# A change to a kernel

A Trainium2 kernel in raw Bass. Each change is traced through the code before it is run; then its result is given, and at the end why.

## The inputs

From the reference program:

~~~python
D_MODEL = 1024
BATCH = 1
SEQ = 512
DEPTH = 1
DEC_BATCH = 1
DEC_SEQ = 64
PAST_LEN = 128
CHUNK = 64
Q_BLOCK = 128
ROPE_THETA = 500000.0
EPS = 1e-6
H_A = 8
Q_LORA = 384
KV_LORA = 256
QK_NOPE = 64
QK_ROPE = 32
V_A = 128
MLA_SCALE = 1.0 / math.sqrt(QK_NOPE + QK_ROPE)
H_B = 8
D_B = 64
V_B = 2 * D_B
ROT_B = D_B // 4
DIFF_SCALE = 1.0 / math.sqrt(D_B)
N_GROUPS = 4
EXP_PER_GROUP = 8
N_EXPERTS = N_GROUPS * EXP_PER_GROUP
TOP_K_IN_GROUP = 2
D_EXPERT = 256
D_PLE = 256
IN_SIZES = (Q_LORA, KV_LORA, QK_ROPE, H_B * 2 * D_B, H_B * 2 * D_B, H_B * V_B, D_MODEL, D_MODEL)
IN_COLS = sum(IN_SIZES)
IN_OFFSETS = tuple(sum(IN_SIZES[:i + 1]) for i in range(len(IN_SIZES) - 1))
kernel_name = 'hybrid_mla_diffattn_hmoe_stream_step'
~~~

The reference program's inputs, by name, type and shape:

~~~text
x_prompt: float32 [1, 512, 1024]
x_sample: float32 [1, 64, 1024]
p_prompt: float32 [1, 1, 512, 256]
p_sample: float32 [1, 1, 64, 256]
cache_mla_ckv: float32 [1, 1, 128, 256]
cache_mla_krope: float32 [1, 1, 128, 32]
cache_diff_k: float32 [1, 1, 128, 8, 2, 64]
cache_diff_v: float32 [1, 1, 128, 8, 128]
g_mix: float32 [1, 1024]
w_in: float32 [1, 1024, 5792]
g_q_lat: float32 [1, 384]
w_uq: float32 [1, 384, 768]
g_kv_lat: float32 [1, 256]
w_uk: float32 [1, 256, 512]
w_uv: float32 [1, 256, 1024]
g_mla_qn: float32 [1, 64]
g_mla_qr: float32 [1, 32]
g_mla_kn: float32 [1, 64]
g_mla_kr: float32 [1, 32]
g_diff_q: float32 [1, 64]
g_diff_k: float32 [1, 64]
lambda_q1: float32 [1, 64]
lambda_k1: float32 [1, 64]
lambda_q2: float32 [1, 64]
lambda_k2: float32 [1, 64]
g_diff_sub: float32 [1, 128]
w_out: float32 [1, 1024, 1024]
g_ffn: float32 [1, 1024]
w_router_grp: float32 [1, 1024, 4]
b_router_grp: float32 [1, 4]
w_router_exp: float32 [1, 1024, 32]
b_router_exp: float32 [1, 32]
w_exp_in: float32 [1, 32, 1024, 512]
w_exp_out: float32 [1, 32, 256, 1024]
g_ple: float32 [1, 1024]
w_ple_gate: float32 [1, 1024, 1024]
w_ple_proj: float32 [1, 256, 1024]
~~~

## The kernel

This version passes the check below. Parts that the changes do not touch are left out, as marked.

~~~python
import math
from contextlib import ExitStack
import numpy as np
import concourse.bass as bass
from concourse import mybir
F32 = mybir.dt.float32
F32R = mybir.dt.float32r
I32 = mybir.dt.int32
U32 = mybir.dt.uint32
ACT = mybir.ActivationFunctionType
ALU = mybir.AluOpType
AX = mybir.AxisListType
P = 128
D = 1024
SEQ, DEC, PAST = 512, 64, 128
CHUNK = 64
PT = SEQ // P
TILES = PT + 1
ROWS = [P] * PT + [DEC]
# ... lines 20 to 25 left out
QL, KVL, NOPE, RD = 384, 256, 64, 32
# ... lines 27 to 29 left out
VB = 128
# ... lines 31 to 33 left out
NG, EPG = 4, 8
NE = NG * EPG
DE = 256
# ... lines 37 to 44 left out
class Item:
    def __init__(self, name, kind, src, col, width, kt, tiles, lhs, split, half=0):
        self.name, self.kind, self.src, self.col, self.width = name, kind, src, col, width
        self.kt, self.tiles, self.lhs, self.split, self.half = kt, tiles, lhs, split, half
def plan():
    columns, at = {}, 0
# ... lines 51 to 62 left out
    uv = [Item("uv", "store", "w_uv", 512 * half, 512, 2, TILES + 1, "ckv", False, half) for half in range(2)]
    latent = [Item("uk", "norm", "w_uk", 0, 512, 2, TILES + 1, "ckv", False), uv[0], uq[0], uv[1], uq[1]]
    out = [Item("out", "residual", "w_out", 512 * half, 512, 8, TILES, "act", True, half) for half in range(2)]
    return first, latent, out
def number(keys):
    return {k: i for i, k in enumerate(keys)}
def trunk(nc, a, o):
    first, latent, outp = plan()
    phases = [first, latent, outp]
    items = [c for ph in phases for c in ph]
    start = {id(ph): sum(len(x) for x in phases[:i]) for i, ph in enumerate(phases)}
    out0, out1 = start[id(outp)], start[id(outp)] + 1
    TILE_ORDER = [0, 3, 4, 2, 1]
    OUT_ORDER = [PT] + list(range(PT))
    def order(i):
        return TILE_ORDER if i == out0 else OUT_ORDER if i == out1 else range(items[i].tiles)
    units = number([(i, t) for i, c in enumerate(items) for t in order(i)])
    granules = number([(i, g) for i, c in enumerate(items) if c.split for g in range(c.kt // 2)])
    normed = number([(i, t) for i, c in enumerate(items) if c.kind == "norm" for t in range(c.tiles)])
    normitems = number([i for i, c in enumerate(items) if c.kind == "norm"])
    RAW, RING = 3, 2
# ... lines 84 to 92 stand in the diff
    CHUNKS = EG // 2
    LAG = {"b": 3, "a": 4}
    NORM_AT = {3 * t + 4: t for t in range(TILES)}
    TURN_AT = {3 * t + 6: t for t in range(TILES)}
    LAST_ORDER = [TILES - 1] + list(range(TILES - 1))
    TURN_IN = {1: (0, 1), 2: (2, 3), 3: (PT,)}
    PROJ_SPLIT = 10
    def subs(i):
        c = items[i]
        return 2 if c.name == "uk" else 1 if c.kind == "norm" else 0
    tgroups = [("x", t, s) for t in range(TILES) for s in range(2)]
    tgroups += [("cache_k", 0, 0), ("cache_k", 0, 1), ("cache_ckv", 0, 0)]
    tgroups += [(i, t, s) for i in range(len(first)) for t in range(items[i].tiles) for s in range(subs(i))]
    tgroups += [("attn_b", n, 0) for n in range(H * TILES)]
    last_uq = len(first) + len(latent) - 1
    tgroups += [(i, t, s) for i in range(len(first), last_uq) for t in range(items[i].tiles) for s in range(subs(i))]
    for n in range(H * TILES + LAG["a"]):
        tgroups += [("attn_a", n - LAG["a"], 0)] if n >= LAG["a"] else []
        tgroups += [(last_uq, TURN_AT[n], 0)] if n in TURN_AT else []
    tgroups += [("merged", t, s) for t in TILE_ORDER for s in range(2)]
    tgroups += [("hn", t, s) for t in range(TILES) for s in range(2)]
    tg = number(tgroups)
    with ExitStack() as ctx:
        def sb(name, shape, dt=F32, c=ctx):
            return c.enter_context(nc.sbuf_tensor(name, shape, dt))
        def sem(name):
            return ctx.enter_context(nc.semaphore(name))
        def dram(name, shape, dt=F32):
            return nc.dram_tensor(name, shape, dt, kind="Internal").ap()
        acc = ctx.enter_context(nc.psum_tensor("acc", [P, 6, 512], F32))
        tp = ctx.enter_context(nc.psum_tensor("tp", [P, 2, 512], F32))
# ... lines 124 to 126 left out
        ident = sb("ident", [P, P])
        small = sb("small", [P, 512])
        weights = ExitStack()
        raw = sb("raw", [P, RAW, 2, 512], c=weights)
# ... lines 131 to 171 left out
        w_uk = sb("w_uk", [P, 2, 512], c=inner)
        w_uv = sb("w_uv", [P, 2, 1024], c=inner)
        pr = sb("pr", [P, 3, 2, 512], c=inner)
        prT = sb("prT", [P, 2, 4, P], c=inner)
        inner.close()
        halves2 = ExitStack()
        lhi2 = sb("lhi2", [P, TILES, 8, P], F32R, c=halves2)
        llo2 = sb("llo2", [P, TILES, 8, P], F32R, c=halves2)
        halves2.close()
        early.close()
        h = sb("h", [P, TILES, D])
        src_row = sb("src_row", [P, PAIRS + 2], I32)
        dst_row = sb("dst_row", [P, PAIRS], I32)
        gate_of = sb("gate_of", [P, PAIRS])
        expert_of = sb("expert_of", [1, 2 * PAIRS + 2], I32)
        n_blocks = sb("n_blocks", [1, 2], I32)
        row_in = sb("row_in", [P, 1], I32)
        row_out = sb("row_out", [P, 1], I32)
        gate_in = sb("gate_in", [P, 1])
        xg = sb("xg", [P, 2, D])
        xT = sb("xT", [P, 8, P])
# ... lines 193 to 202 stand in the diff
        token = sb("token", [P, TILES, 3], c=route)
        before = sb("before", [P, P], c=route)
# ... lines 205 to 211 stand in the diff
        wp_hi = sb("wp_hi", [P, 8, D], F32R)
        proj = ExitStack()
        wj_raw = sb("wj_raw", [P, 2, D], c=proj)
        proj.close()
        wj_lo = sb("wj_lo", [P, 2, D], F32R)
        wj_hi = sb("wj_hi", [P, 2, D], F32R)
        plo = sb("plo", [P, PT * DP + 2 * DEC], F32R)
        ye = [zs[:, 2 * j:2 * j + 2, :].rearrange("p a n -> p (a n)") for j in range(2)]
        def h_half(lo, u):
            return h_halves[:, 2 * (u % 2) + lo, :].rearrange("p (k r) -> p k r", r=P)
        hT = raw[:, 0:2, :, :].rearrange("p b a n -> p (b a n)").rearrange("p (b k r) -> p b k r", b=2, r=P)
        xn = raw[:, 2, :, :].rearrange("p a n -> p (a n)")
        big = xg[:, :, :].rearrange("p b n -> p (b n)")
        square_junk = rt[:, 2560:3584]
        ysum = raw_e[:, SPARE:SPARE + 8, :].rearrange("p (b j) n -> p b j n", b=4)
        def p_half(lo, t):
            if not lo:
                return phi[:, t, :, 0:ROWS[t]]
            return plo[:, DP * t:DP * t + 2 * ROWS[t]].rearrange("p (k r) -> p k r", k=2)
        def ptok(t):
            return sq[:, 0:DP] if t == PT else zs[:, 4 + t // 2, DP * (t % 2):DP * (t % 2) + DP]
        def pj(t):
            return raw_e[:, t, :] if t < PT else xT[:, :, :].rearrange("p k r -> p (k r)")
# ... lines 235 to 246 left out
        ld_raw = [sem(f"ld_raw{s}") for s in range(RAW)]
# ... lines 248 to 366 left out
        ds = bass.ds
# ... lines 368 to 374 left out
            sem("logits_done"), sem("grp_shift"), sem("grp_exp"), sem("exp2_in"), sem("exp2_out"))
        hot_done, rank_done, plan_in, plan_done, routed = (
            sem("hot_done"), sem("rank_done"), sem("plan_in"), sem("plan_done"), sem("routed"))
        ld_e = [sem(f"ld_e{j}") for j in range(SLOTS_E)]
        ld_xg = [sem(f"ld_xg{j}") for j in range(2)]
        used_e, t_e, xa_e, xd_e = sem("used_e"), sem("t_e"), sem("xa_e"), sem("xd_e")
        silu_e, g_e, tg_e, gt_e = sem("silu_e"), sem("g_e"), sem("tg_e"), sem("gt_e")
        ya_e, yd_e = sem("ya_e"), sem("yd_e")
        sent_e = [sem(f"sent_e{j}") for j in range(2)]
        ld_m, ld_xm, sent_m, gate_m, own_m, in_m = (sem("ld_m"), sem("ld_xm"), sem("sent_m"), sem("gate_m"),
                                                    sem("own_m"), sem("in_m"))
        left_e = sem("left_e")
        sp_steps = sem("sp_steps")
        pool_steps = sem("pool_steps")
        moe_done = sem("moe_done")
        y_added, f_sq, f_rstd, ld_p = sem("y_added"), sem("f_sq"), sem("f_rstd"), sem("ld_p")
        ld_wp, ld_wj, hi_p, lo_p = sem("ld_wp"), sem("ld_wj"), sem("hi_p"), sem("lo_p")
        hi_j, lo_j, p_hi = sem("hi_j"), sem("lo_j"), sem("p_hi")
        p_turned, p_copied, pj_done, pj_act, pj_dve = (sem("p_turned"), sem("p_copied"), sem("pj_done"),
                                                       sem("pj_act"), sem("pj_dve"))
# ... lines 395 to 420 stand in the diff
                    with eng.If(i * 2 < n):
                        pair(i)
        def late_sync(sp):
            def store_rows(idx):
                t = OUT_ORDER[idx]
                sp.wait_ge(hn_done, idx + 1)
# ... lines 427 to 443 stand in the diff
            for k in range(2):
                gate_weights(k)
            sp.wait_ge(hn_sent, 16 * TILES)
            gate_weights(2)
            sp.dma_start(wj_raw[:, :, :], a["w_ple_proj"].rearrange("(k p) n -> p k n", p=P)).then_inc(ld_wj, 16)
            sp.dma_start(gcol_ple, a["g_ple"].rearrange("(k p) -> p k", p=P),
                         allow_slow_non_contiguous=True).then_inc(ld_wp, 16)
            sp.wait_ge(routed, 1)
# ... lines 452 to 467 stand in the diff
                if u >= 4:
                    sp.wait_ge(f_sq, u - 3)
                sp.dma_start(ysum[0:ROWS[t], u % 4, :, :],
                             y_rows.rearrange("(j n) d -> n j d", j=2)[t * P:t * P + ROWS[t], :, :]
                             ).then_inc(ld_rows[u % 4], 16)
            for u, t in enumerate(LAST_ORDER):
                dst = o["y_p"][t * P:t * P + P, :] if t < PT else o["y_s"]
                for half in range(2):
                    cols = slice(512 * half, 512 * half + 512)
                    sp.wait_ge(h_final, 2 * u + half + 1)
                    sp.dma_start(dst[:, cols], h[0:ROWS[t], t, cols]).then_inc(st_y, 16)
            sp.wait_ge(st_y, 16 * 2 * TILES)
        def late_tensor(pe, turn):
            pe.wait_ge(hot_done, 1)
            pe.wait_ge(ones_set, 1)
            ranks = acc[:, 5, 0:(TILES + 1) * NE].rearrange("p (t e) -> p t e", e=NE)
            mm = pe.matmul(ranks, before[:, :], R["hot"][:, :, :], start=True, stop=False)
            for u in range(TILES):
                left = TILES - u
                mm = pe.matmul(ranks[:, u + 1:, :], ones[:, :],
                               R["hot"][:, u, :].unsqueeze(1).broadcast_to([P, left, NE]), start=False,
                               stop=(u == TILES - 1))
            mm.then_inc(rank_done, 1)
            for n in range(2 * TILES):
                if n % TILES == 0:
                    pe.wait_ge(plan_in, n // TILES + 1)
                mm = pe.matmul(acc[:, 0, 0:3 * PAIRS], R["in_block"][:, n, :], R["what"][:, n, :], start=(n == 0),
                               stop=(n == 2 * TILES - 1))
            mm.then_inc(plan_done, 1)
            pe.wait_ge(routed, 1)
# ... lines 498 to 537 stand in the diff
                if i >= 2:
                    pe.wait_ge(ya_e, i - 1)
                    pe.wait_ge(yd_e, i - 1)
                outputs(slots_of(i), i % 2, weights_of(i))
            pe.wait_ge(ld_xg[0], 16)
            turn_tokens(0)
            for i in range(FIXED):
                slots, weights = slots_of(i), weights_of(i)
                pe.wait_ge(xa_e, i + 1)
                pe.wait_ge(xd_e, i + 1)
                if i in TURN_IN:
                    if i == 1:
                        pe.wait_ge(ld_p, 16 * TILES)
                    for n, t in enumerate(TURN_IN[i]):
                        for k in range(2):
                            at = DP * n + P * k
                            tr = pe.transpose(tp[:, 0, at:at + ROWS[t]], ptok(t)[0:ROWS[t], P * k:P * k + P],
                                              ident[0:ROWS[t], 0:ROWS[t]])
                    tr.then_inc(p_turned, 1)
                hidden(slots, weights)
                if i in TURN_IN:
                    pe.wait_ge(p_copied, i)
                if i + 1 < FIXED:
                    pe.wait_ge(ld_xg[(i + 1) % 2], 16 * ((i + 1) // 2 + 1))
                    turn_tokens((i + 1) % 2)
                if i < FIXED - 1:
                    pe.wait_ge(g_e, i + 1)
                    turn_hidden()
                if i == FIXED - 2:
                    continue
                if i == FIXED - 1:
                    finish_pair(i - 1)
                    pe.wait_ge(g_e, i + 1)
                    turn_hidden()
                finish_pair(i)
            n = pe.value_load(n_blocks[0:1, 0:1], min_val=1, max_val=NBLK)
            def pair(i):
                pe.wait_ge(ld_xm, i * 16 - 16 * (FIXED - 1))
                turn_tokens(0)
# ... lines 577 to 589 stand in the diff
            pe.wait_ge(yd_e, FIXED)
            for t in range(TILES):
                for half in range(2):
                    if t >= 2:
                        pe.wait_ge(pj_dve if half else pj_act, t - 1)
                    for k in range(2):
                        for x, w in ((0, 0), (0, 1), (1, 0)):
                            mm = pe.matmul(acc[0:ROWS[t], 4 * (t % 2) + half, :], p_half(x, t)[:, k, :],
                                           (wj_hi, wj_lo)[w][:, k, 512 * half:512 * half + 512],
                                           start=(k + x + w == 0), stop=(k == 1 and x == 1))
                    mm.then_inc(pj_done, 1)
            def turn_h(u):
                for s in range(2):
                    pe.wait_ge(y_added, 2 * u + s + 1)
                    if u:
                        pe.wait_ge(h_lo, 2 * u - 1 + s)
                    for j in range(4):
                        tr = pe.transpose(tp[:, s, j * P:j * P + P],
                                          h[:, LAST_ORDER[u], (4 * s + j) * P:(4 * s + j) * P + P], ident[:, :])
                    tr.then_inc(h_turned, 1)
            turn_h(0)
# ... lines 611 to 614 left out
            for u in range(TILES):
                for half in range(2):
                    if u >= 3:
                        pe.wait_ge(gate_act, 2 * (u - 3) + half + 1)
                    for k in range(8):
                        if half == 0 and k % 4 == 0:
                            pe.wait_ge(h_lo, 2 * u + k // 4 + 1)
                        for x, w in ((0, 0), (0, 1), (1, 0)) if u else ((0, 0), (0, 1)):
                            mm = pe.matmul(acc[:, 2 * (u % 3) + half, :], h_half(x, u)[:, k, :],
                                           (wp_hi, wp_lo)[w][:, k, 512 * half:512 * half + 512],
                                           start=(k + x + w == 0), stop=(k == 7 and (x == 1 or (u == 0 and w == 1))))
                    mm.then_inc(gate_done, 1)
                    if half == 0 and u + 1 < TILES:
                        turn_h(u + 1)
        def late_scalar(act):
# ... lines 630 to 634 left out
            def tokens(i):
                act.wait_ge(t_e, i * 2 + 1)
                act.activation(xT[:, 0:4, :], tp[:, 0, :].rearrange("p (k r) -> p k r", r=P),
                               ACT.Copy).then_inc(xa_e, 1)
            def silu(i, used):
                act.wait_ge(used_e, used)
                act.activation(gg[:, :], acc[:, 0, 0:DE], ACT.Silu).then_inc(silu_e, 1)
            def turned_hidden(i):
                act.wait_ge(tg_e, i + 1)
                act.activation(gT[:, :, :], acc[:, 1, 0:DE].rearrange("p (k r) -> p k r", r=P),
                               ACT.Copy).then_inc(gt_e, 1)
            def result(i, j, gate, used):
                act.wait_ge(used_e, used)
                act.activation(ye[j][:, 0:512], acc[:, 2 + 2 * j, :], ACT.Copy, scale=gate).then_inc(ya_e, 1)
# ... lines 649 to 661 left out
            for i in range(FIXED - 2):
                if i in TURN_IN:
                    turned_p(i)
                silu(i, hidden_used(i))
                tokens(i + 1)
                turned_hidden(i)
                if i >= 2:
                    act.wait_ge(sent_e[i % 2], 16 * (i // 2))
                result(i, i % 2, gate_of[:, i:i + 1], output_used(i))
                if i == PROJ_SPLIT:
                    act.wait_ge(ld_wj, 16)
                    for k in range(2):
                        act.activation(wj_hi[:, k, :], wj_raw[:, k, :], ACT.Copy).then_inc(hi_j, 1)
            i = FIXED - 2
            silu(i, hidden_used(i))
            tokens(i + 1)
            turned_hidden(i)
            gate_halves(range(0, 3))
            silu(i + 1, hidden_used(i + 1))
            gate_halves(range(3, 5))
            act.wait_ge(sent_e[i % 2], 16 * (i // 2))
            result(i, i % 2, gate_of[:, i:i + 1], output_used(i))
            i = FIXED - 1
            turned_hidden(i)
            act.wait_ge(sent_e[i % 2], 16 * (i // 2))
            result(i, i % 2, gate_of[:, i:i + 1], output_used(i))
            gate_halves(range(5, 8))
# ... lines 689 to 695 stand in the diff
                result(i, 0, gate_in[:, :], i * CHUNKS + CHUNKS)
            more_pairs(act, n, pair)
            for t in range(TILES):
                act.wait_ge(pj_done, 2 * t + 1)
                act.activation(pj(t)[0:ROWS[t], 0:512], acc[0:ROWS[t], 4 * (t % 2), :], ACT.Copy).then_inc(pj_act, 1)
            act.activation(ss_f[0:1, TILES:TILES + 1], neghalf[0:1, 0:1], ACT.Sigmoid)
            for u in range(TILES + 1):
                if u < TILES:
                    t = LAST_ORDER[u]
                    for s in range(2):
                        act.wait_ge(h_turned, 2 * u + s + 1)
                        if u >= 2 and not s:
                            act.wait_ge(gate_done, 2 * (u - 2) + 2)
                        act.activation(h_half(0, u)[:, 4 * s:4 * s + 4, 0:ROWS[t]],
                                       tp[:, s, :].rearrange("p (k r) -> p k r", r=P)[:, :, 0:ROWS[t]],
                                       ACT.Copy).then_inc(h_hi, 1)
                    act.wait_ge(y_added, 2 * u + 2)
                    act.activation(ysum[:, u % 4, 0, :], h[:, t, :], ACT.Square,
                                   accum_out=ss_f[:, t:t + 1]).then_inc(f_sq, 1)
                if u:
                    v, t = u - 1, LAST_ORDER[u - 1]
                    act.wait_ge(f_rstd, v + 1)
                    if not v:
                        for half in range(2):
                            act.wait_ge(gate_done, half + 1)
                            act.activation(zs[0:DEC, half, :], acc[DEC:P, half, :], ACT.Copy).then_inc(up_copied, 1)
# ... lines 722 to 726 left out
                    for half in range(2):
# ... lines 728 to 730 left out
                        act.activation(zs[:, 2 * (v % 3) + half, :], acc[:, 2 * (v % 3) + half, :], ACT.Sigmoid,
                                       scale=r_f[:, t:t + 1]).then_inc(gate_act, 1)
        R, at = {}, 0
        for name, shape in (("lg", (TILES, 8)), ("m8", (TILES, 8)), ("le", (TILES, NE)), ("v8", (TILES, 8)),
# ... lines 735 to 737 left out
                            ("cnt", (NE,)), ("cum", (NE,)), ("startof", (NE,)), ("later", (TILES, NE)), ("slot", (2 * TILES,)),
# ... lines 739 to 752 left out
        R["what"] = xT[:, :, :].rearrange("p k r -> p (k r)")[:, 0:10 * 3 * PAIRS].rearrange("p (a b) -> p a b", b=3 * PAIRS)
        at = base + TILES * NE
# ... lines 755 to 761 left out
        def late_vector(dve, link, last_rows):
# ... lines 763 to 809 left out
            ranks = acc[:, 5, 0:(TILES + 1) * NE].rearrange("p (t e) -> p t e", e=NE)
# ... lines 811 to 826 left out
            for j in range(2):
                ins = dve.tensor_reduce(R["slot"][:, j * TILES:j * TILES + TILES], R["hot1"][:, j, :, :], AX.X,
                                        ALU.add)
            link(ins)
            for j in range(2):
                ins = dve.tensor_tensor(R["slot"][:, j * TILES:j * TILES + TILES],
                                        R["slot"][:, j * TILES:j * TILES + TILES], token[:, :, 2], ALU.add)
            link(ins)
            n2 = 2 * TILES
            link(dve.tensor_tensor(R["ge"], io_pair.unsqueeze(1).broadcast_to([P, n2, PAIRS + 1]),
                                   R["slot"].unsqueeze(2).broadcast_to([P, n2, PAIRS + 1]), ALU.is_le))
            dve.tensor_tensor(R["oh_blk"], R["ge"][:, :, 0:PAIRS], R["ge"][:, :, 1:PAIRS + 1], ALU.subtract)
            link(dve.tensor_reduce(R["nge"], R["ge"], AX.X, ALU.add))
            link(dve.scalar_tensor_tensor(R["slot"], R["nge"], -float(P), R["slot"], ALU.mult, ALU.add))
            link(dve.tensor_scalar(R["slot"], R["slot"], float(P), None, ALU.add))
            for j in range(2):
                part_ = slice(j * TILES, j * TILES + TILES)
                dve.tensor_tensor(R["in_block"][:, part_, :], R["slot"][:, part_].unsqueeze(2).broadcast_to([P, TILES, P]),
# ... lines 845 to 863 left out
            pl3 = acc[:, 0, 0:3 * PAIRS].rearrange("p (a b) -> p a b", b=PAIRS)
# ... lines 865 to 873 left out
            def tokens(i):
                dve.wait_ge(t_e, i * 2 + 2)
                dve.tensor_copy(xT[:, 4:8, :], tp[:, 1, :].rearrange("p (k r) -> p k r", r=P)).then_inc(xd_e, 1)
            def product(i):
                dve.wait_ge(silu_e, i + 1)
                dve.tensor_tensor(gg[:, :], acc[:, 0, DE:2 * DE], gg[:, :], ALU.mult).then_inc(g_e, 1)
            def result(i, j, gate, used):
                dve.wait_ge(used_e, used)
                dve.tensor_scalar(ye[j][:, 512:D], acc[:, 3 + 2 * j, :], gate, None, ALU.mult).then_inc(yd_e, 1)
# ... lines 883 to 895 left out
            for i in range(FIXED - 2):
# ... lines 897 to 908 left out
            i = FIXED - 2
# ... lines 910 to 916 left out
            i = FIXED - 1
# ... lines 918 to 921 left out
            def pair(i):
                dve.wait_ge(ya_e, i)
                dve.wait_ge(yd_e, i)
                dve.tensor_copy(gate_in[:, :], gate_of[:, ds(i, 1)]).then_inc(gate_m, 1)
                tokens(i)
                product(i)
                dve.wait_ge(gate_m, i - (FIXED - 1))
                dve.wait_ge(left_e, i - (FIXED - 1))
                result(i, 0, gate_in[:, :], i * CHUNKS + CHUNKS)
            more_pairs(dve, n, pair)
            for t in range(TILES):
                dve.wait_ge(pj_done, 2 * t + 2)
                dve.tensor_copy(pj(t)[0:ROWS[t], 512:D], acc[0:ROWS[t], 4 * (t % 2) + 1, :]).then_inc(pj_dve, 1)
# ... lines 935 to 946 left out
            def h_low(u):
                for s in range(2):
                    dve.wait_ge(h_hi, 2 * u + s + 1)
                    rows = ROWS[LAST_ORDER[u]]
                    dst = h_half(1, u)[:, 4 * s:4 * s + 4, :] if u else h_half(0, 0)[:, 4 * s:4 * s + 4, DEC:P]
                    dve.tensor_tensor(dst, tp[:, s, :].rearrange("p (k r) -> p k r", r=P)[:, :, 0:rows],
                                      h_half(0, u)[:, 4 * s:4 * s + 4, 0:rows].bitcast(F32),
                                      ALU.subtract).then_inc(h_lo, 1)
            def gated(u):
                t = LAST_ORDER[u]
                rows = ROWS[t]
                if not u:
                    dve.wait_ge(pj_act, TILES)
                    dve.wait_ge(pj_dve, TILES)
                    for half in range(2):
                        dve.wait_ge(up_copied, len(low_index) + half + 1)
                        dve.tensor_tensor(zs[0:DEC, half, :], zs[0:DEC, half, :], acc[0:DEC, half, :],
# ... lines 964 to 978 left out
        def late_gpsimd(pool, link, inverse_rms):
# ... lines 980 to 986 left out
            def gather(i):
                pool.indirect_dma_start(xg[:, i % 2, :], None, hn_rows,
# ... lines 989 to 992 left out
            for i in range(FIXED):
                if i + 2 < FIXED:
# ... lines 995 to 1001 left out
            for j in range(2):
                pool.wait_ge(sent_e[j], 16 * (FIXED // 2))
            pool.sem_inc(left_e, 1)
            n = pool.value_load(n_blocks[0:1, 0:1], min_val=1, max_val=NBLK)
            def pair(i):
                pool.tensor_copy(row_in[:, :], src_row[:, ds(i, 1)]).then_inc(in_m, 1)
                pool.wait_ge(in_m, i - (FIXED - 1))
                pool.wait_ge(t_e, i * 2)
                pool.sem_inc(pool_steps, 1)
                pool.indirect_dma_start(xg[:, 0, :], None, hn_rows,
                                        bass.IndirectOffsetOnAxis(ap=row_in[:, :], axis=0),
                                        bounds_check=REAL - 1, oob_is_err=False).then_inc(ld_xm, 16)
                pool.tensor_copy(row_out[:, :], dst_row[:, ds(i, 1)]).then_inc(own_m, 1)
                pool.wait_ge(own_m, i - (FIXED - 1))
# ... lines 1016 to 1021 left out
                pool.wait_ge(sent_m, i * 16 - 16 * (FIXED - 1))
# ... lines 1023 to 1033 left out
        def load_granule(sp, i, g):
            c, n = items[i], granules[(i, g)]
            if n >= RAW:
                sp.wait_ge(lo_done, n - RAW + 1)
            src = a[c.src].rearrange("(k p) n -> p k n", p=P)[:, 2 * g:2 * g + 2, c.col:c.col + c.width]
            sp.dma_start(raw[:, n % RAW, :, 0:c.width], src).then_inc(ld_raw[n % RAW], 16)
        @block.sync
        def _(sp):
            load_granule(sp, 0, 0)
            sp.dma_start(ident[:, :], a["c_ident"]).then_inc(ld_ident, 16)
# ... lines 1044 to 1098 left out
            rest = [(i, g) for i in phase_items(outp) for g in range(items[i].kt // 2)]
            for hd in range(H):
# ... lines 1101 to 1104 left out
                    sp.wait_ge(pv_done["b"], TILES * H)
                sp.dma_start(vh[:, hd % 2, :, :],
                             va_rows.rearrange("(t p) n -> p t n", p=P)[:, :, cols]).then_inc(ld_v[hd % 2], 16)
                if hd == 1:
                    for i, g in rest[:RAW]:
                        load_granule(sp, i, g)
                if hd == 6:
                    for i, g in rest[RAW:RAW + 2]:
                        load_granule(sp, i, g)
            load_granule(sp, *rest[RAW + 2])
            sp.dma_start(w_r[:, :, 0:NG], a["w_rg"].rearrange("(k p) n -> p k n", p=P)).then_inc(ld_late, 16)
            sp.dma_start(w_r[:, :, NG:NG + NE], a["w_re"].rearrange("(k p) n -> p k n", p=P)).then_inc(ld_late, 16)
            sp.dma_start(gcol_ffn, a["g_ffn"].rearrange("(k p) -> p k", p=P),
                         allow_slow_non_contiguous=True).then_inc(ld_late, 16)
            sp.dma_start(b_r[:, 0:NG], a["b_rg"].partition_broadcast(P)).then_inc(ld_late, 16)
            sp.dma_start(b_r[:, NG:NG + NE], a["b_re"].partition_broadcast(P)).then_inc(ld_late, 16)
            sp.dma_start(iota[:, :], a["c_iota"].partition_broadcast(P)).then_inc(ld_late, 16)
            sp.dma_start(token[:, :, :], a["c_token"].rearrange("(t p) n -> p t n", p=P)).then_inc(ld_late, 16)
            sp.dma_start(before[:, :], a["c_before"]).then_inc(ld_late, 16)
            sp.wait_ge(t_copied, copied[("merged", TILE_ORDER[-1], 1)] + 1)
            for t in range(TILES):
# ... lines 1126 to 1135 stand in the diff
                return [(j, P, j * P) for j in range(t + 1)]
            return [(CACHE, PAST, SEQ), (PT, DEC, SEQ + PAST)]
        @block.tensor
        def _(pe):
            pe.wait_ge(ld_ident, 16)
            def turn(key, blocks, rows=P, cols=P, pitch=P):
                wait_bank_for(pe, key)
                bank = tg[key] % 2
                for j, src in enumerate(blocks):
                    last = pe.transpose(tp[0:cols, bank, j * P:j * P + rows], src, ident[0:rows, 0:rows])
                last.then_inc(t_done, 1)
            def products(i, g, k, t, bank):
                c, kk = items[i], 2 * g + k
                rows = slice(t * P, t * P + P)
                hi, lo = [x[:, kk, rows] if i < len(first) else x[:, t, kk, :]
                          for x in ((lhi, llo) if i < len(first) else (lhi2, llo2))]
                W = [w[:, k, 0:c.width] for w in w_halves(i, g)]
                if t == PT:
                    for w in range(2):
                        mm = pe.matmul(bank, hi, W[w], start=(kk == 0 and w == 0),
                                       stop=(kk == c.kt - 1 and w == 1))
                    return mm
                for x, w in ((hi, 0), (hi, 1), (lo, 0)):
                    mm = pe.matmul(bank, x, W[w], start=(kk == 0 and x is hi and w == 0),
                                   stop=(kk == c.kt - 1 and x is lo))
                return mm
            def multiply(i, between, turn_next=None):
# ... lines 1163 to 1165 left out
                for g in range(steps):
                    if c.split:
                        pe.wait_ge(lo_done, granules[(i, g)] + 1)
                    for n, t in enumerate(order(i) if c.split else range(c.tiles)):
                        bank = acc[:, t, 0:c.width]
# ... lines 1171 to 1180 left out
                        if c.split:
                            for k in range(2):
                                mm = products(i, g, k, t, bank)
                        else:
                            L = {"q_lat": q_latT, "ckv": ckvT}[c.lhs]
                            W = {"w_uq": w_uq, "w_uk": w_uk, "w_uv": w_uv}[c.src]
                            for k in range(c.kt):
                                mm = pe.matmul(bank, L[:, k, t * P:t * P + P], W[:, k, c.col:c.col + c.width],
                                               start=(k == 0), stop=(k == c.kt - 1))
                        if g == steps - 1:
                            mm.then_inc(z_done, 1)
                    if c.split and g < steps - 1:
                        mm.then_inc(w_used, 1)
# ... lines 1194 to 1232 left out
            def attention(ph, maps):
                name = "attn_" + ph
                def scores(n):
# ... lines 1236 to 1243 left out
                    if ph == "a":
                        mm = pe.matmul(acc[0:ROWS[t], score_bank(ph, n, 0), 0:nk], qT[:, hd, q],
                                       kT[:, hd, k0:k0 + nk], start=True, stop=True)
                    else:
                        for c in range(maps):
                            dims = slice(DB * c, DB * c + DB)
                            mm = pe.matmul(acc[0:ROWS[t], score_bank(ph, n, c), 0:nk], qT[dims, hd, q],
                                           kT[dims, hd, k0:k0 + nk], start=True, stop=(t == PT))
                        for c in range(maps if t < PT else 0):
                            dims = slice(DB * c, DB * c + DB)
                            mm = pe.matmul(acc[:, score_bank(ph, n, c), nk - CHUNK:nk], mask[dims, 0:P],
                                           mask[dims, P:P + CHUNK], start=False, stop=True)
                    mm.then_inc(s_done[ph], 1)
                def turn_probs(n):
# ... lines 1258 to 1265 left out
                    for j, (_, nk, _) in enumerate(key_tiles(t)):
                        last = pe.transpose(tp[0:nk, bank, j * P:j * P + ROWS[t]],
                                            probs(ph, n, 0)[0:ROWS[t], at:at + nk], ident[0:ROWS[t], 0:ROWS[t]])
                        at += nk
                    last.then_inc(t_done, 1)
                def values(n):
# ... lines 1272 to 1280 left out
                    for j, (slot, nk, _) in enumerate(kt_):
                        mm = pe.matmul(acc[0:ROWS[t], 4 + n % 2, 0:VB], prT[0:nk, n % 2, j, 0:ROWS[t]],
                                       vh[0:nk, hd % 2, slot, :], start=(j == 0), stop=(j == len(kt_) - 1))
                    mm.then_inc(pv_done[ph], 1)
# ... lines 1285 to 1326 left out
            def router(idx):
# ... lines 1328 to 1334 left out
                for k in range(8):
                    mm = pe.matmul(acc[:, PT + idx % 2, 0:NG + NE], hT[:, idx % 2, k, :], w_r[:, k, :],
                                   start=(k == 0), stop=(k == 7))
                mm.then_inc(logits_done, 1)
            turn_merged(0)
            multiply(out0, lambda g: None, turn_merged)
            for idx, t in enumerate(OUT_ORDER):
                bank = acc[:, (PT + 1 + idx) % 6, :]
                if idx:
                    pe.wait_ge(y_done, y_index[(out0, idx - 1)] + 1)
                for g in range(4):
                    if not idx:
                        pe.wait_ge(lo_done, granules[(out1, g)] + 1)
                    for k in range(2):
                        mm = products(out1, g, k, t, bank)
                    if g == 1 and idx:
                        turn_rows(idx - 1)
                mm.then_inc(z_done, 1)
# ... lines 1353 to 1358 left out
        def _(act):
# ... lines 1360 to 1366 left out
            def split_hi(i, g):
                c, n = items[i], granules[(i, g)]
                act.wait_ge(ld_raw[n % RAW], 16 * (n // RAW + 1))
                wait_ring_free(act, n)
                if c.src == "w_in":
                    act.wait_ge(ld_gain, 16)
                    for k in range(2):
                        ins = act.activation(w_halves(i, g)[0][:, k, 0:c.width], raw[:, n % RAW, k, 0:c.width], ACT.Copy,
# ... lines 1375 to 1377 left out
                act.activation(w_halves(i, g)[0][:, :, 0:c.width], raw[:, n % RAW, :, 0:c.width],
                               ACT.Copy).then_inc(hi_done, 1)
            def copy_out(i, tiles=range(TILES + 1)):
                c = items[i]
                for t in tiles:
# ... lines 1383 to 1387 left out
                    src = acc[:, t, 0:c.width]
                    scale = 1.0
                    if c.src == "w_in":
                        act.wait_ge(x_rstd, t + 1)
                        scale = r_x[:, t:t + 1]
                    if c.split and t == PT:
                        if uses_zs(i):
                            wait_slot_free(act, i, t)
                        act.activation(low_part(i), acc[DEC:P, t, 0:c.width], ACT.Copy,
                                       scale=r_x[DEC:P, t:t + 1] if c.src == "w_in" else 1.0).then_inc(up_copied, 1)
# ... lines 1398 to 1400 left out
                    elif uses_zs(i):
                        wait_slot_free(act, i, t)
                        act.activation(zs[:, t, 0:c.width], src, ACT.Copy, scale=scale).then_inc(z_copied, 1)
                    elif c.name == "uv":
                        act.wait_ge(outz[t], 16 * out_count(i - 1, t))
                        act.activation(uv_tile(t), src, ACT.Copy).then_inc(z_copied, 1)
                    elif c.kind == "gate":
                        at = (0 if c.name == "ga" else D) + 512 * c.half
                        act.activation(gates[:, t, at:at + 512], src, ACT.Sigmoid, scale=scale).then_inc(z_copied, 1)
# ... lines 1410 to 1455 left out
            def attention(ph, maps):
                name = "attn_" + ph
                n_units = H * TILES
                def exps(n):
# ... lines 1460 to 1464 left out
                    for c in range(maps):
                        b = score_bank(ph, n, c)
                        act.activation(probs(ph, n, c)[0:rows, 0:nk], acc[0:rows, b, 0:nk], ACT.Exp,
# ... lines 1468 to 1483 left out
                def square_out(n):
# ... lines 1485 to 1490 left out
                    act.activation(sq[0:rows, 0:VB], acc[0:rows, 4 + n % 2, 0:VB], ACT.Square,
# ... lines 1492 to 1517 left out
            def lift(i, bank):
                act.wait_ge(z_done, units[(i, PT)] + 1)
                wait_slot_free(act, i, PT)
                act.activation(zs[0:DEC, PT, :], acc[DEC:P, bank, :], ACT.Copy).then_inc(up_copied, 1)
# ... lines 1522 to 1538 left out
        def _(dve):
# ... lines 1540 to 1544 left out
            def split_lo(i, g):
                c, n = items[i], granules[(i, g)]
                dve.wait_ge(hi_done, n + 1)
                if c.src == "w_in":
                    for k in range(2):
                        ins = dve.scalar_tensor_tensor(w_halves(i, g)[1][:, k, 0:c.width], raw[:, n % RAW, k, 0:c.width],
# ... lines 1551 to 1555 left out
                dve.tensor_tensor(w_halves(i, g)[1][:, :, 0:c.width], raw[:, n % RAW, :, 0:c.width],
                                  w_halves(i, g)[0][:, :, 0:c.width].bitcast(F32), ALU.subtract).then_inc(lo_done, 1)
            def halve_lo(name, s, t, n, hi, lo):
# ... lines 1559 to 1563 left out
                dst = lo if t < PT else hi[:, :, DEC:P]
                dve.tensor_tensor(dst,
                                  tp[:, tg[(name, t, s)] % 2, 0:n * P].rearrange("p (k r) -> p k r", r=P)[:, :, 0:ROWS[t]],
                                  hi[:, :, 0:ROWS[t]].bitcast(F32), ALU.subtract).then_inc(t_copied, 1)
            def copy_group(key, dst, rows, n, width):
                dve.wait_ge(t_done, tg[key] + 1)
                src = tp[0:rows, tg[key] % 2, 0:n * P].rearrange("p (k r) -> p k r", r=P)[:, :, 0:width]
                dve.tensor_copy(dst, src).then_inc(t_copied, 1)
# ... lines 1572 to 1620 left out
            def normalise(i, tiles):
# ... lines 1622 to 1627 left out
                for t in tiles:
# ... lines 1629 to 1651 left out
                    for g, nm in zip(gs, names):
                        dst = grouped(z, g) if c.name != "uk" else keys[:, :, 0:NOPE]
                        ins = dve.tensor_tensor(dst, grouped(z, g),
# ... lines 1655 to 1672 left out
            def logits(idx):
# ... lines 1674 to 1676 left out
                lgt = acc[:, PT + idx % 2, 0:NG + NE]
# ... lines 1678 to 1684 left out
            def add_low(i):
                c = items[i]
                dve.wait_ge(up_copied, low_index[i] + 1)
                if c.src == "w_in":
                    ins = dve.scalar_tensor_tensor(low_part(i), acc[0:DEC, PT, 0:c.width], r_x[0:DEC, PT:PT + 1],
                                                   low_part(i), ALU.mult, ALU.add)
                else:
                    ins = dve.tensor_tensor(low_part(i), acc[0:DEC, PT, 0:c.width], low_part(i), ALU.add)
# ... lines 1693 to 1764 left out
            def attention(ph, maps):
                n_units = H * TILES
                def maxima(n):
# ... lines 1768 to 1772 left out
                    dve.tensor_reduce(negmax[0:rows, b:b + maps], acc[0:rows, b:b + maps, 0:nk], AX.X, ALU.max,
# ... lines 1774 to 1800 left out
                def gate_out(n):
# ... lines 1802 to 1804 left out
                    out = acc[0:rows, 4 + n % 2, 0:VB]
# ... lines 1806 to 1842 left out
            def add_rows(i, t, bank):
# ... lines 1844 to 1848 left out
                dve.tensor_tensor(hh, hh, acc[0:ROWS[t], bank, :], ALU.add).then_inc(y_done, 1)
# ... lines 1850 to 1871 left out
        def _(pool):
# ... lines 1873 to 1877 left out
            def inverse_rms(dst, src, n, size, eps_scale=1.0):
                f = eps_scale
                link(pool.tensor_scalar(src, src, 1.0 / (size * f), EPS / f, ALU.mult, ALU.add))
                return pool.tensor_tensor(dst, src, neghalf[:, 0:n], ALU.pow)
# ... lines 1882 to 1947 left out
            link(pool.memset(xg[:, :, :], 0.0))
# ... lines 1949 to 1955 left out
        half = r // 2
# ... lines 1957 to 1975 left out
def kernel(**inputs):
# ... lines 1977 to 1980 left out
    arrays = {
# ... lines 1982 to 1988 left out
        "w_ei": flat("w_exp_in", NE * D, 2 * DE), "w_eo": flat("w_exp_out", NE * DE, D),
# ... lines 1990 to 2010 left out
~~~

## The check

Each version is built for the chip and then run in the instruction-level simulator with its race detector on. The run must end, and the outputs must be finite and agree with the reference within bounds. A version can fail by a data race, a semaphore race, a deadlock, NaN or inf, wrong values, a read of memory that it has not written, or a refusal by the build. The simulator fills memory that was never written with NaN and refuses most reads of bytes that still belong to an earlier tile.

## Change 1, to the kernel above

~~~diff
--- before.py
+++ after.py
@@ -84,9 +84,9 @@
     QZ = 3
     RSUM = 6
     DEFERRED = [range(0, 2), range(2, 4), range(4, TILES), range(0)]
-    EG, SLOTS_E = 12, 25
+    EG, SLOTS_E, TILES_E = 6, 12, 25
     SPARE = 5
-    PRELOADED, EARLY_TILES = 25, 14
+    PRELOADED, EARLY_UNITS = 12, 7
     SPLIT_OUT = {20: 0, 24: 1}
     PAIRS = (NBLK + 1) // 2
     FIXED = NE // 2
@@ -193,10 +193,10 @@
         gg = sb("gg", [P, DE])
         gT = sb("gT", [P, 2, P])
         route = ExitStack()
-        sb("first_slots", [P, EARLY_TILES, D], c=route)
+        sb("first_slots", [P, 2 * EARLY_UNITS, D], c=route)
         whi_out = sb("whi_out", [P, 2, 2, 512], F32R, c=route)
         wlo_out = sb("wlo_out", [P, 2, 2, 512], F32R, c=route)
-        sb("other_slots", [P, SLOTS_E - EARLY_TILES, D], c=route)
+        sb("other_slots", [P, TILES_E - 2 * EARLY_UNITS, D], c=route)
         w_r = sb("w_r", [P, 8, NG + NE], c=route)
         b_r = sb("b_r", [P, NG + NE], c=route)
         iota = sb("iota", [P, 320], c=route)
@@ -205,7 +205,7 @@
         ones = sb("ones", [P, P], c=route)
         route.close()
         slots = ExitStack()
-        raw_e = sb("raw_e", [P, SLOTS_E, D], c=slots)
+        raw_e = sb("raw_e", [P, TILES_E, D], c=slots)
         slots.close()
         sb("last_rows", [P, SPARE + 8, D])
         h_halves = sb("h_halves", [P, 4, D], F32R)
@@ -395,26 +395,27 @@
         h_turned, h_hi, h_lo, gate_done, gate_act, h_final, st_y = (
             sem("h_turned"), sem("h_hi"), sem("h_lo"), sem("gate_done"), sem("gate_act"), sem("h_final"), sem("st_y"))
         def slot_of(n):
-            return n % SLOTS_E
+            return (n + EARLY_UNITS) % SLOTS_E
         def landed(n):
             return 16 * (n // SLOTS_E + 1)
         def hidden_used(i):
-            return i * CHUNKS + (4 if i < FIXED - 1 else 2)
+            return i * CHUNKS + (2 if i < FIXED - 1 else 1)
         def output_used(i):
-            return i * CHUNKS + CHUNKS + (4 if i == FIXED - 2 else 0)
+            return i * CHUNKS + CHUNKS + (2 if i == FIXED - 2 else 0)
         def chunk_used(n):
             return CHUNKS * (n // EG) + (n % EG) // 2 + 1
-        def expert_tile(sp, e, q, slot, landing):
-            c = q // 2
-            if c < 4:
-                src = a["w_ei"][ds(e * D + 2 * c * P, 2 * P), :].rearrange("(p j) n -> p j n", j=2)
-                sp.dma_start(raw_e[:, slot, :].rearrange("p (j n) -> p j n", j=2), src).then_inc(landing, 16)
+        def expert_unit(sp, e, q, at, landing):
+            c, dst = q // 2, raw_e[:, at:at + 2, :]
+            if c < 2:
+                src = a["w_ei"][ds(e * D + 4 * c * P, 4 * P), :].rearrange("(p j) n -> p j n", j=4)
+                dst = dst.rearrange("p a n -> p (a n)").rearrange("p (j n) -> p j n", j=4)
             else:
-                sp.dma_start(raw_e[:, slot, :], a["w_eo"][ds(e * DE + (c - 4) * P, P), :]).then_inc(landing, 16)
-        def fixed_tile(sp, n):
+                src = a["w_eo"][ds(e * DE, DE), :].rearrange("(p j) n -> p j n", j=2)
+            sp.dma_start(dst, src).then_inc(landing, 16)
+        def fixed_unit(sp, n):
             if n >= SLOTS_E:
                 sp.wait_ge(used_e, chunk_used(n - SLOTS_E))
-            expert_tile(sp, 2 * (n // EG) + n % 2, n % EG, slot_of(n), ld_e[slot_of(n)])
+            expert_unit(sp, 2 * (n // EG) + n % 2, n % EG, 2 * slot_of(n), ld_e[slot_of(n)])
         def more_pairs(eng, n, pair):
             with eng.If(NE < n):
                 with eng.Fori(FIXED, PAIRS) as i:
@@ -427,17 +428,16 @@
                 sp.dma_start(hn_rows[t * P:t * P + ROWS[t], :], xn[0:ROWS[t], :]).then_inc(hn_sent, 16)
             def gate_weights(k):
                 sp.dma_start(wp_raw[:, k, :], a["w_ple_gate"][k * P:k * P + P, :]).then_inc(ld_wp, 16)
-            free_with = {1: (18, 23), 2: (19, 24), 3: (20,)}
+            free_with = {2: (2,)}
             for idx in range(TILES - 1):
                 store_rows(idx)
                 sp.wait_ge(z_done, units[(out1, OUT_ORDER[idx])] + 1)
                 for n in free_with.get(idx, ()):
-                    fixed_tile(sp, n)
+                    fixed_unit(sp, n)
             sp.wait_ge(z_done, len(units))
-            for n in (14, 15, 16, 17, 21, 22):
-                fixed_tile(sp, n)
-                if n == 17:
-                    store_rows(TILES - 1)
+            for n in (0, 1, 3, 4):
+                fixed_unit(sp, n)
+            store_rows(TILES - 1)
             for k in range(3, 8):
                 gate_weights(k)
             sp.wait_ge(logits_done, TILES)
@@ -452,16 +452,16 @@
             for t in range(TILES):
                 sp.dma_start(ptok(t)[0:ROWS[t], :], a["p"][t * P:t * P + ROWS[t], :]).then_inc(ld_p, 16)
             a14, a15 = EG * (FIXED - 2), EG * (FIXED - 1)
-            last_tiles = [*range(a14, a14 + 8), *range(a15, a15 + 8), *range(a14 + 8, a15), *range(a15 + 8, a15 + EG)]
+            last_tiles = [*range(a14, a14 + 4), *range(a15, a15 + 4), *range(a14 + 4, a15), *range(a15 + 4, a15 + EG)]
             for n in [*range(PRELOADED, a14), *last_tiles]:
-                fixed_tile(sp, n)
+                fixed_unit(sp, n)
             n = sp.value_load(n_blocks[0:1, 0:1], min_val=1, max_val=NBLK)
             def pair(i):
                 e = [sp.value_load(expert_of[0:1, ds(i * 2 + j, 1)], min_val=0, max_val=NE - 1) for j in range(2)]
                 sp.wait_ge(used_e, i * CHUNKS)
                 sp.sem_inc(sp_steps, 1)
                 for q in range(EG):
-                    expert_tile(sp, e[q % 2], q, SPARE + q, ld_m)
+                    expert_unit(sp, e[q % 2], q, SPARE + 2 * q, ld_m)
             more_pairs(sp, n, pair)
             sp.wait_ge(moe_done, 1)
             for u, t in enumerate(LAST_ORDER):
@@ -498,40 +498,40 @@
             def turn_tokens(j):
                 for s in range(2):
                     for k in range(4):
-                        at = 2 * P * (2 * s + k // 2) + k % 2
                         tr = pe.transpose(tp[:, s, k * P:k * P + P],
-                                          xg[:, j, at:2 * P * (2 * s + k // 2) + 2 * P:2], ident[:, :])
+                                          xg[:, j, 4 * P * s + k:4 * P * s + 4 * P:4], ident[:, :])
                     tr.then_inc(t_e, 1)
             def hidden(slots, before_chunk):
-                for c in range(4):
+                for c in range(2):
                     before_chunk(c)
-                    for k in range(2):
+                    for k in range(4):
                         for b in range(2):
                             rows = slice(SLOTS * b, SLOTS * b + SLOTS)
-                            mm = pe.matmul(acc[rows, 0, :], xT[:, 2 * c + k, rows],
-                                           raw_e[:, slots[2 * c + b], 512 * k:512 * k + 512],
-                                           start=(c == 0 and k == 0), stop=(c == 3 and k == 1))
+                            at = slots[2 * c + b]
+                            mm = pe.matmul(acc[rows, 0, :], xT[:, 4 * c + k, rows],
+                                           raw_e[:, at + k // 2, 512 * (k % 2):512 * (k % 2) + 512],
+                                           start=(c == 0 and k == 0), stop=(c == 1 and k == 3))
                     mm.then_inc(used_e, 1)
             def turn_hidden():
                 for k in range(2):
-                    tr = pe.transpose(acc[:, 1, k * P:k * P + P], gg[:, k * P:k * P + P], ident[:, :])
+                    tr = pe.transpose(acc[:, 1, k * P:k * P + P], gg[:, k:DE:2], ident[:, :])
                 tr.then_inc(tg_e, 1)
             def outputs(slots, j, before_chunk):
-                for c in range(4, CHUNKS):
-                    before_chunk(c)
+                before_chunk(2)
+                for k in range(2):
                     for half in range(2):
                         for b in range(2):
                             rows = slice(SLOTS * b, SLOTS * b + SLOTS)
-                            mm = pe.matmul(acc[rows, 2 + 2 * j + half, :], gT[:, c - 4, rows],
-                                           raw_e[:, slots[2 * c + b], 512 * half:512 * half + 512],
-                                           start=(c == 4), stop=(c == CHUNKS - 1))
-                    mm.then_inc(used_e, 1)
+                            mm = pe.matmul(acc[rows, 2 + 2 * j + half, :], gT[:, k, rows],
+                                           raw_e[:, slots[4 + b] + k, 512 * half:512 * half + 512],
+                                           start=(k == 0), stop=(k == 1))
+                mm.then_inc(used_e, 1)
             def slots_of(i):
-                return [slot_of(EG * i + q) for q in range(EG)]
+                return [2 * slot_of(EG * i + q) for q in range(EG)]
             def weights_of(i):
                 def weights(c):
                     for q in (2 * c, 2 * c + 1):
-                        pe.wait_ge(ld_e[slots_of(i)[q]], landed(EG * i + q))
+                        pe.wait_ge(ld_e[slot_of(EG * i + q)], landed(EG * i + q))
                 return weights
             def finish_pair(i):
                 pe.wait_ge(gt_e, i + 1)
@@ -577,13 +577,13 @@
                 pe.wait_ge(xa_e, i + 1)
                 pe.wait_ge(xd_e, i + 1)
                 pe.wait_ge(ld_m, i * (16 * EG) - 16 * EG * (FIXED - 1))
-                hidden(range(SPARE, SPARE + EG), lambda c: None)
+                hidden(range(SPARE, SPARE + 2 * EG, 2), lambda c: None)
                 pe.wait_ge(g_e, i + 1)
                 turn_hidden()
                 pe.wait_ge(gt_e, i + 1)
                 pe.wait_ge(ya_e, i)
                 pe.wait_ge(yd_e, i)
-                outputs(range(SPARE, SPARE + EG), 0, lambda c: None)
+                outputs(range(SPARE, SPARE + 2 * EG, 2), 0, lambda c: None)
             more_pairs(pe, n, pair)
             pe.wait_ge(lo_j, 2)
             pe.wait_ge(ya_e, FIXED)
@@ -689,7 +689,7 @@
             n = act.value_load(n_blocks[0:1, 0:1], min_val=1, max_val=NBLK)
             def pair(i):
                 tokens(i)
-                silu(i, i * CHUNKS + 4)
+                silu(i, i * CHUNKS + 2)
                 turned_hidden(i)
                 act.wait_ge(gate_m, i - (FIXED - 1))
                 act.wait_ge(left_e, i - (FIXED - 1))
@@ -1126,10 +1126,9 @@
                 sp.dma_start(h[0:ROWS[t], t, :], a["x"][t * P:t * P + ROWS[t], :]).then_inc(ld_h, 16)
             for n, (i, g) in enumerate(rest[RAW + 3:]):
                 load_granule(sp, i, g)
-                for tile in range(2 * n, 2 * n + 2):
-                    fixed_tile(sp, tile)
-            for tile in range(2 * len(rest[RAW + 3:]), EARLY_TILES):
-                fixed_tile(sp, tile)
+                fixed_unit(sp, SLOTS_E - EARLY_UNITS + n)
+            for unit_ in range(SLOTS_E - EARLY_UNITS + len(rest[RAW + 3:]), SLOTS_E):
+                fixed_unit(sp, unit_)
             late_sync(sp)
         def key_tiles(t):
             if t < PT:
~~~

### Trace

1. Hunks in order.
   - Constants: `EG` 12→6, `SLOTS_E` 25→12, new `TILES_E` 25, `PRELOADED` 12, `EARLY_UNITS` 7; `CHUNKS = EG // 2` becomes 3.
   - `first_slots`, `other_slots` and `raw_e`: sizes rewritten with the new names.
   - Helpers: `slot_of`, `hidden_used`, `output_used`, `expert_unit`, `fixed_unit`; semaphores `ld_e`, `used_e`.
   - `late_sync`: `free_with`, final preloads, position of `store_rows(TILES - 1)`, `last_tiles`, dynamic `pair`.
   - PE: `turn_tokens`, `hidden`, `turn_hidden`, `outputs`, `slots_of`, `weights_of`; banks acc 0 to 5, both tp banks.
   - PE and ACT dynamic pairs: slot ranges and the count `i * CHUNKS + 2`.
   - Early loads in the sync block.

2. Space. `first_slots` is 2*7 = 14 tiles, as before. `other_slots` is 25-14 = 11, as before. `raw_e` is 25. No address moves. `whi_out` and `wlo_out` are 2048 words each, so they cover tiles 14-15 and 16-17. `ld_e` has 12 semaphores instead of 25.

3. Slot map: `return (n + EARLY_UNITS) % SLOTS_E`.
   - Units 0..4 go to slots 7..11, tiles 14-15, 16-17, 18-19, 20-21, 22-23.
   - Units 5..11 go to slots 0..6, tiles 0..13.
   - Units 12 and 95 go to slots 7 and 6. The highest tile is 23, inside 25.
   - Does `landed(n)` still count uses? Unit 0 asks slot 7 for 16, unit 12 for 32. Unit 5 asks slot 0 for 16, unit 17 for 32. The counts match.

4. Are all 12 preloads issued exactly once? `rest` has 2*4 = 8 granules and RAW is 3, so `rest[RAW + 3:]` has 2. The loop gives units 5 and 6, then `range(5 + 2, 12)` gives 7..11. `late_sync` gives unit 2, then 0, 1, 3, 4. The later loop starts at `PRELOADED` = 12. Complete, without repeats.

5. Do the preloads overwrite live operands of the out projection? Early units touch only tiles 0..13, at the point where those tiles were filled before. Unit 2 fills tiles 18-19 after `z_done` for `OUT_ORDER[2]`, which is t=1. The passing code released 18 after idx 1 and 19 after idx 2. `z_done` rises in PE order, so the new wait covers both. Units 0 and 1 hit the `whi_out`/`wlo_out` bytes, and units 3 and 4 hit tiles 20..23. All four follow `sp.wait_ge(z_done, len(units))`, after the last product. Tile 23 was releasable at idx 1 and 20 at idx 3, so this is later than needed.

6. Tiles 21 and 22 used to follow `store_rows(TILES - 1)`; now they precede it. Did they need its `hn_done` wait? The store reads `xn`, a view of `raw[:, 2]`, which is not a slot. `lhi2` and `llo2` have one 1024-word row per t, and the release pattern 18/23, 19/24, 20 fits t=0, 1, 2, leaving 21 and 22 for the last product, t=3. Both are PE operands ended by the full `z_done`. The allocations between are left out, but the printed evidence points to no other reader.

7. DMA shapes.
   - For c=0,1 the source is 512 rows of 512 as `(p j) n`, j=4: [128,4,512]. The destination `raw_e[:, at:at+2, :]` is 2048 words per partition viewed as [4,512]. They agree.
   - For c=2, 256 rows of 1024 with j=2 give [128,2,1024] on both sides.
   - For e=31, rows end at 32768 in `w_ei` and 8192 in `w_eo`, both the exact array ends. Partitions are dim 0 throughout, as the Trainium skill's SBUF page requires.

8. Does the contraction pair the right rows? Slot partition p, column block k of chunk c holds row 512c+4p+k. It is read at `at + k // 2`, columns `512 * (k % 2)`: k=3 is tile at+1, columns 512..1023. `xT[:, 4 * c + k]` comes from `xg[:, j, 4 * P * s + k:4 * P * s + 4 * P:4]` with s=c. For s=1, k=3 this is 515, 519, ..., 1023: 128 columns. The rows match.

9. Output side. `gg[:, k:DE:2]` puts hidden dimension 2p+k in `gT[:, k]`; k=1 gives 1..255, 128 entries. The output unit stores row 2p+k in tile at+k, and `slots[4 + b] + k` reads it. `gg` is [P,256], so every element is covered.

10. PSUM flags. `hidden` has 8 products per b, start at c=0,k=0 and stop at c=1,k=3; the two b groups share bank 0 in different partition halves. `outputs` nests half inside k, as before inside c. The halves are banks 2+2j and 3+2j, so interleaving opens separate groups in separate banks. By the Trainium skill's PSUM page, a start clears only its own bank and written quadrants. Each (half, b) starts at k=0 and stops at k=1.

11. `used_e` counts. `hidden` adds 2 and `outputs` adds 1, so 3 per pair.
   - i=0: hidden 2, output 3.
   - i=7: 23 and 24; helpers give 21+2 and 21+3.
   - Tail: hidden(14) reaches 44, hidden(15) 46, outputs(14) 47, outputs(15) 48. `hidden_used(14)` = 44, `hidden_used(15)` = 45+1 = 46, `output_used(14)` = 45+2 = 47, `output_used(15)` = 48.

   All agree. The increment sits on the last matmul, and the tensor engine page says matmuls complete in program order.

12. Reuse waits. Unit 12 waits for `chunk_used(0)` = 1, after chunk 0 of pair 0, the last reader of slot 7. Unit 16 (slot 11) waits for `chunk_used(4)` = 3, the output chunk. Unit 95 waits for `chunk_used(83)` = 39+2+1 = 42, before the reordered tail; pair 14's formula is never used. `last_tiles` is 84..87, 90..93, 88,89, 94,95, which is PE's order. Unit 90 waits for 40, reached before hidden(14). Could SP block PE? Each load of pair i waits only on pair i-2, already finished ahead of hidden(i) in PE's queue for i ≤ 15. No cycle.

13. Does PE wait before each read? `weights_of` uses `ld_e[slot_of(EG*i+q)]`, while `slots_of` holds doubled tile indices. `hidden` calls it for c=0,1 (q 0..3) and `before_chunk(2)` covers q 4,5. A slot has one DMA outstanding, since its next load follows consumption, so the full multiple of 16 is unambiguous.

14. Dynamic pairs. Six DMAs fill tiles 5,7,...,15 and their successors, 5..16. `ld_m` gains 96 per pair; for i=16 PE waits for 16*96-15*96 = 96. SP waits for `used_e` 48, then 51. ACT's `silu` wait is 48+2, which hidden reaches, and the result wait is 51. `range(SPARE, SPARE + 12, 2)` has six entries, enough for `slots[5]`. Later `ysum` and `pj` loads and writes still follow the pairs through `moe_done` and PE order.

15. Are intermediates safe? Turning tokens of i+1 still follows hidden(i) on PE, so `xT` is free when `t_e` rises. `gg` is rewritten after hidden(i)'s increment, behind turn_hidden(i-1). `gT` is rewritten after `tg_e`, behind the previous outputs. The tail keeps turn_hidden(15) behind finish_pair(14).

16. Weighing. Counts, row permutations, bounds and reuse waits agree on every trip traced. The riskiest new access is the load of units 3 and 4 into tiles 20..23 ahead of the last row store; `sp.wait_ge(z_done, len(units))` closes it as far as the printed lines show. The forecast is a pass, with residual doubt from unseen aliases and any unseen uses of the constants.

Verdict before the run: it passes the check (chance of passing: 90 in 100).

### Result

The version passed the check. It also gave the right result on a Trainium2 chip.

## Why change 1 passed

A near version failed with a data race:

~~~text
RaceCondition: Single-core race (core 0)
WRITE(wp_hi) without proper synchronization with prior op WRITE(raw_e) that updates ld_e8 to 128, but this WRITE only waited on ld_e8 >= 112. The prior op is SDMA packets on HWDGE queue of SP (qSPDynamicHW) engines 0,1,2,3,4,5,6,7,8,9,10,11,12,13,14,15 (#249 on engine 0).
Prior Instruction I-480 :  SP DMACopy wait:S[used_e]>=41 out=[dt.float32@raw_e_set+16384:[[25600, 128], [1, 2048]]] in=[dt.float32@in_w_ei_set+15990784:[[2048, 128], [1, 2048]]] queue=qSPDynamicHW mode=Copy oob_is_err=True cce_op=AluOpType.bypass single_packet=False ant_dge_precooked=True  update:S[ld_e8]+=16
[cut]
~~~

From that version to this one:

~~~diff
--- before.py
+++ after.py
@@ -396,5 +396,5 @@
             sem("h_turned"), sem("h_hi"), sem("h_lo"), sem("gate_done"), sem("gate_act"), sem("h_final"), sem("st_y"))
         def slot_of(n):
-            return n % SLOTS_E
+            return (n + EARLY_UNITS) % SLOTS_E
         def landed(n):
             return 16 * (n // SLOTS_E + 1)
@@ -429,5 +429,5 @@
             def gate_weights(k):
                 sp.dma_start(wp_raw[:, k, :], a["w_ple_gate"][k * P:k * P + P, :]).then_inc(ld_wp, 16)
-            free_with = {2: (9,)}
+            free_with = {2: (2,)}
             for idx in range(TILES - 1):
                 store_rows(idx)
@@ -436,5 +436,5 @@
                     fixed_unit(sp, n)
             sp.wait_ge(z_done, len(units))
-            for n in (7, 8, 10, 11):
+            for n in (0, 1, 3, 4):
                 fixed_unit(sp, n)
             store_rows(TILES - 1)
@@ -1127,6 +1127,6 @@
             for n, (i, g) in enumerate(rest[RAW + 3:]):
                 load_granule(sp, i, g)
-                fixed_unit(sp, n)
-            for unit_ in range(len(rest[RAW + 3:]), EARLY_UNITS):
+                fixed_unit(sp, SLOTS_E - EARLY_UNITS + n)
+            for unit_ in range(SLOTS_E - EARLY_UNITS + len(rest[RAW + 3:]), SLOTS_E):
                 fixed_unit(sp, unit_)
             late_sync(sp)
~~~

The weak point is the reuse of expert slots by `wp_hi`. After `slots.close()`, `last_rows` takes `SPARE + 8` = 13 tiles of `raw_e`, `h_halves` takes 4, and `wp_hi` starts at tile 17 and covers 17 to 24. ACT calls `gate_halves(range(0, 3))` after `silu(14)`, which waited for `used_e` 44: both hidden chunks of pair 14 are consumed, but nothing of pair 15. Rows 0 to 2 presumably fill tiles 17 to 19; the body is left out.

With `return (n + EARLY_UNITS) % SLOTS_E`, those tiles belong last to units 85 and 86, both hidden units of pair 14. Tiles 20-21 hold unit 87 and 22-23 hold unit 88; pair 15 sits in tiles 2 to 13.

In the near version, `return n % SLOTS_E` puts unit 92, chunk 1 of pair 15, in slot 8, tiles 16-17. The message fits exactly: offset 16384 is tile 16; `used_e>=41` is `chunk_used(80)`; source offset 15990784 is expert 30, row 512; 128 is `landed(92)`, while 112 is `landed(80)`. So `wp_hi` was written with only the previous landing known. The deciding rule, that here ACT's overwrite of what the DMA wrote must be ordered after that DMA's full count, is in the message and agrees with the Trainium skill's DMA page.

The trace in hindsight. The forecast was right. Steps 3, 11 and 12 supply the needed numbers (slot rotation, count 44, tail order), but no step asks which buffer reuses the slots' tiles after `slots.close()`. The overlap of `wp_hi` with tiles 17 to 24 is missed, and step 16 names units 3 and 4 as the greatest risk instead. Step 6 rested partly on left-out allocations, inferring the layout of `lhi2` and `llo2` from the release pattern; step 15 relied on unchanged ordering. The pass, in the simulator and on the chip, settles those doubts for this kernel and these inputs.

To carry over. When a change renumbers a ring of DMA slots, map the last units to bytes and check every later buffer laid over them: its first write must be ordered after the landing and last read of the final unit there, not of the unit one turn earlier.
